# A change to a kernel

A Trainium2 kernel in raw Bass. Each change is traced through the code before it is run; then its result is given, and at the end why.

## The inputs

From the reference program:

~~~python
D_MODEL = 1024
BATCH = 1
SEQ = 512
DEPTH = 2
GRID_W = 64
CTX_LEN = 256
HEAD_DIM = 64
D_MIX = D_MODEL
W_SC = D_MIX // 4
W_CF = D_MIX // 4
W_GA = D_MIX // 4
W_WA = D_MIX - W_SC - W_CF - W_GA
N_HEADS_GA = W_GA // HEAD_DIM
N_KV_GA = N_HEADS_GA // 2
N_HEADS_WA = W_WA // HEAD_DIM
N_KV_WA = N_HEADS_WA // 2
SC_WIDTH = 3
CF_WIDTH = 31
WINDOW = 128
BLOCK = 128
ROPE_THETA = 10000.0
N_GROUPS = 4
N_PER_GROUP = 8
N_EXPERTS = N_GROUPS * N_PER_GROUP
TOP_K = 2
D_EXPERT = D_MODEL // 2
MOE_BLOCK = 128
NORM_EPS = 1e-6
NEG = -1e30
PROJ_SIZES = (W_SC, W_SC, W_SC, 2 * W_CF,
              W_GA, N_KV_GA * HEAD_DIM, N_KV_GA * HEAD_DIM,
              W_WA, N_KV_WA * HEAD_DIM, N_KV_WA * HEAD_DIM)
D_IN = sum(PROJ_SIZES)
kernel_name = 'hybrid_head_group_flow_block'
_drawn_inputs = setup_inputs
def setup_inputs(seed: int = 0) -> dict:
    key = jax.random.key(seed)
    ks = iter(jax.random.split(key, 27))
    L, D = DEPTH, D_MODEL
    def nrm(shape, scale):
        return jax.random.normal(next(ks), shape, jnp.float32) * scale
    def gain(shape):
        return 1.0 + nrm(shape, 0.05)
    return {
        'x': nrm((BATCH, SEQ, D), 1.0),
        'c': nrm((BATCH, D), 1.0),
        'ctx': nrm((BATCH, CTX_LEN, D), 1.0),
        'c_ctx': nrm((D,), 1.0),
        'mod_w': nrm((L, D, 6 * D), 0.5 * D ** -0.5),
        'mod_b': nrm((L, 6 * D), 0.02),
        'norm1_g': gain((L, D)),
        'norm2_g': gain((L, D)),
        'w_in': nrm((L, D, D_IN), D ** -0.5),
        'conv_a_w': nrm((L, SC_WIDTH, W_SC), SC_WIDTH ** -0.5),
        'conv_b_w': nrm((L, CF_WIDTH, W_CF), CF_WIDTH ** -0.5),
        'conv_b_b': nrm((L, W_CF), 0.02),
        'ln_b_g': gain((L, W_CF)),
        'ln_b_b': nrm((L, W_CF), 0.02),
        'qn_c_g': gain((L, HEAD_DIM)),
        'kn_c_g': gain((L, HEAD_DIM)),
        'qn_d_g': gain((L, HEAD_DIM)),
        'kn_d_g': gain((L, HEAD_DIM)),
        'sink_d': nrm((L, N_HEADS_WA), 0.5),
        'w_out': nrm((L, D_MIX, D), D_MIX ** -0.5),
        'rg_w': nrm((L, D, N_GROUPS), D ** -0.5),
        'rg_b': nrm((L, N_GROUPS), 0.01),
        're_w': nrm((L, D, N_EXPERTS), D ** -0.5),
        're_b': nrm((L, N_EXPERTS), 0.01),
        'e_gate': nrm((L, N_EXPERTS, D, D_EXPERT), D ** -0.5),
        'e_up': nrm((L, N_EXPERTS, D, D_EXPERT), D ** -0.5),
        'e_down': nrm((L, N_EXPERTS, D_EXPERT, D), D_EXPERT ** -0.5),
    }
def setup_inputs(seed=0):
    import zlib
    import numpy as np
    out = dict(_drawn_inputs(seed))
    spreads = {}
    factors = {'ctx': 2.824,
     'conv_b_b': 7.803,
     'ln_b_g': 5.269,
     'ln_b_b': 8.0,
     'qn_c_g': 8.0,
     'kn_c_g': 8.0,
     'qn_d_g': 8.0,
     'kn_d_g': 8.0,
     'sink_d': 8.0,
     'rg_b': 52.759,
     're_b': 6.211}
    for name, (base, spread) in spreads.items():
        noise = np.random.default_rng([zlib.crc32(name.encode()), seed]).standard_normal(out[name].shape)
        drawn = base * np.exp(spread * noise) if base else spread * noise
        out[name] = __import__('jax').numpy.asarray(drawn.astype(out[name].dtype))
    for name, factor in factors.items():
        out[name] = (out[name] * factor).astype(out[name].dtype)
    return out
~~~

## The kernel

This version passes the check below. Parts that the changes do not touch are left out, as marked.

~~~python
from contextlib import ExitStack
import concourse.bass as bass
from concourse import mybir
F32 = mybir.dt.float32
I32 = mybir.dt.int32
U32 = mybir.dt.uint32
ACT = mybir.ActivationFunctionType
ALU = mybir.AluOpType
AX = mybir.AxisListType
P = 128
D = 1024
KD = D // P
# ... lines 13 to 15 left out
XT, CT = S // P, C // P
NT = XT + CT
TOK = S + C
HD = 64
# ... lines 20 to 22 left out
NE = NG * NPG
DE = 512
B = 64
MAXB = NE + 2 * TOK // B
# ... lines 27 to 33 left out
for _name, _width in (("ident", P), ("ones", P), ("before", P), ("mask_prev", P), ("mask_next", P),
                      ("cos", XT * HD), ("sin", XT * HD), ("slot", 2 * B), ("limit", 2 * TOK // B // 2),
# ... lines 36 to 48 left out
SLOT = 4096
# ... lines 50 to 69 left out
def chunk_of(layer, step):
# ... lines 71 to 73 left out
    if kind == "conv":
        first = 768 if n >= 6 else 512 if n >= 4 else 0
        return "w_in", layer, first, 256 if first == 512 else 512
# ... lines 77 to 80 left out
        if chunk_of(layer, step) not in chunks:
# ... lines 82 to 100 left out
    before = sum(chunks_in(m, slot) + pieces_in(m, slot) for m in range(layer))
# ... lines 102 to 105 left out
def hybrid_flow_block(nc, x, ctx_tokens, conditions, consts, smalls, rows, w_mod, w_in, w_out, w_router,
                      e_gate, e_up, e_down, out):
    stack = ExitStack()
    with stack:
# ... lines 110 to 116 left out
        y_dram = [nc.dram_tensor(f"y_dram{l}", ((2 * (TOK, S)[l] + B) * 2, D // 2), F32, kind="Internal").ap() for l in range(DEPTH)]
        mod_part = [nc.dram_tensor(f"mod_part{l}", (4, 2, 4 * D), F32, kind="Internal").ap() for l in range(DEPTH)]
        mod_vec = [nc.dram_tensor(f"mod_vec{l}", (2, 4 * D), F32, kind="Internal").ap() for l in range(DEPTH)]
        ring = sb("ring", [P, SLOTS, SLOT])
        xres = sb("xres", [P, NT, D])
        r1 = sb("r1", [P, 6144])
        r2 = sb("r2", [P, 6144])
        r3 = sb("r3", [P, 6144])
        const = sb("const", [P, N_CONST])
        small = sb("small", [P, DEPTH, N_SMALL])
        row = sb("row", [P, DEPTH, N_ROW])
        cond = sb("cond", [P, KD, 32])
        mod_row = sb("mod_row", [P, 512])
        mod = sb("mod", [P, DEPTH, 2 * KD, 2])
        mod_in = sb("mod_in", [P, 256])
        amp = sb("amp", [P, 2, KD])
        ssq = sb("ssq", [P, NT])
        rstd = sb("rstd", [P, NT])
        ln_rstd = sb("ln_rstd", [P, NT])
        qk_sum = sb("qk_sum", [P, 8])
        qk_std = sb("qk_std", [P, 8])
        qk_rstd = sb("qk_rstd", [P, 8])
        inverse = mod_row[:, 0:2 * P].rearrange("p (b n) -> p b n", b=2)
        inv_rows = mod_row[:, 2 * P:3 * P]
        stat = sb("stat", [P, 4, 4])
        nsink = sb("nsink", [P, DEPTH, 4])
        router_w = sb("router_w", [P, KD, NG + NE])
        h1T = r1[:, :].rearrange("p (i k t) -> p i k t", i=NT, k=KD)
        kT_pad = r1[:, 0:3072].rearrange("p (g kv t) -> p g kv t", g=2, kv=2)
        prob = r1[:, 3072:4608].rearrange("p (b n) -> p b n", b=2)
        probT = r1[:, 4608:6144].rearrange("p (b n) -> p b n", b=2)
        h2T = r1[:, 0:2048].rearrange("p (b k t) -> p b k t", b=2, k=KD)
        h2_tok = r1[:, 2048:4096].rearrange("p (b n) -> p b n", b=2)
        scratch = r1[:, 4096:5120].rearrange("p (b n) -> p b n", b=2)
        catT = r2[:, :].rearrange("p (k t) -> p k t", k=8)
        glu_w = 15 + S + 15 + C + 15
        glu = r2[:, 3072:3072 + 2 * glu_w].rearrange("p (i t) -> p i t", i=2)
# ... lines 154 to 160 stand in the diff
        hid = r2[:, 5376:5632]
        hidT = r2[:, 5632:5888].rearrange("p (j h t) -> p j h t", j=2, h=2)
        y_rows = r3[:, 4608:5120]
        xn = r3[:, :].rearrange("p (i n) -> p i n", i=NT)
        v_tok = r3[:, 0:1536].rearrange("p (i n) -> p i n", i=NT)
        qT = r3[:, 1536:4608].rearrange("p (i t) -> p i t", i=4)
        kT = r3[:, 4608:6144].rearrange("p (i t) -> p i t", i=2)
        cx_w = 1 + S + 1 + C + 1
        cx = r3[:, 1536:1536 + 2 * cx_w].rearrange("p (i t) -> p i t", i=2)
        conv_a = r3[:, 4608:6144].rearrange("p (i t) -> p i t", i=2)
        g1_b = r3[:, 0:2048].rearrange("p (j n) -> p j n", j=2)
        amp2_b = r3[:, 2048:4096].rearrange("p (j n) -> p j n", j=2)
        sh2_b = r3[:, 4096:6144].rearrange("p (j n) -> p j n", j=2)
        g2_rows = r1[:, 4096:5120].rearrange("p (j n) -> p j n", j=2)
        g2_block = r1[:, 5120:5632]
        y_pair = [v.rearrange("p (c n) -> p c n", c=2) for v in (
            r1[:, 0:2048], r1[:, 2048:4096], r2[:, 0:2048], r2[:, 2048:4096], r2[:, 4096:6144], r3[:, 4096:6144])]
        def part(first, *dims):
# ... lines 179 to 185 stand in the diff
                v = v.rearrange("p (a b c) -> p a b c", a=dims[0], b=dims[1])
            return v
        def cst(name):
            a, n = CONST[name]
            return const[:, a:a + n]
        def sml(layer, name):
            a, n = SMALL[name]
            return small[:, layer, a:a + n]
        ident, ones = cst("ident"), cst("ones")
        blk_table = sb("blk_table", [1, NE + 1], I32)
        list_gather = sb("list_gather", [P, MAXB + 2], U32)
        list_scatter = sb("list_scatter", [P, MAXB + 1], U32)
        list_context = sb("list_context", [P, MAXB + 1])
        idx_gather = sb("idx_gather", [P, 1], U32)
        idx_scatter = sb("idx_scatter", [P, 1], U32)
        gates = sb("gates", [P, 2, NT])
        ps = stack.enter_context(nc.psum_tensor("ps", [P, 8, 512], F32))
        ps_flat = ps[:, :, :].rearrange("p b n -> p (b n)")
        consts_in = sem("consts_in")
        latents_in, context_in = sem("latents_in"), sem("context_in")
        slot_in = [sem(f"slot_in{s}_") for s in range(HELD * len(KINDS))]
        vec = sem("vector_step")
        act_step = sem("scalar_step")
        cond_ready = sem("cond_ready")
        mod_psum = sems("mod_psum")
        mod_rows, mod_turned, mod_ready = sem("mod_rows"), sem("mod_turned"), sem("mod_ready")
        xn_ready = sem("xn_ready")
        rms_std = sems("rms_std")
        h1_psum, h1_act, h1_vec = sem("h1_psum"), sem("h1_act"), sem("h1_vec")
        conv_psum, conv_act, conv_mul = sems("conv_psum"), sem("conv_act"), sem("conv_mul")
        pads_ready = sem("pads_ready")
        qkv_psum, qk_square, qk_sums, qk_stds = sem("qkv_psum"), sem("qk_square"), sem("qk_sums"), sem("qk_stds")
        qk_scaled, qk_ready, qkT_psum, qkT_ready = sem("qk_scaled"), sem("qk_ready"), sem("qkT_psum"), sem("qkT_ready")
        conv_done, ln_psum, ln_centred, ln_sq = sems("conv_done"), sem("ln_psum"), sem("ln_centred"), sem("ln_sq")
        ln_stds, ln_rstds, ln_done = sems("ln_stds"), sems("ln_rstds"), sems("ln_done")
        s_psum, neg_max, exp_done, sink_exp = sems("s_psum"), sems("neg_max"), sems("exp_done"), sems("sink_exp")
# ... lines 222 to 229 left out
        h2_ready, h2_stored = sems("h2_ready"), sems("h2_stored")
# ... lines 231 to 233 left out
        chosen, rank_psum, onehots, list_psum, route_done = (sems("chosen"), sems("rank_psum"), sems("onehots"),
                                                             sems("list_psum"), sems("route_done"))
        idx_copied, gathered, scattered = sems("idx_copied"), sems("gathered"), sems("scattered")
# ... lines 237 to 246 left out
        def tiles_of(layer):
            return NT if layer == 0 else XT
# ... lines 249 to 256 left out
        def early_tiles(layer):
            return tiles_of(layer) - 2
        def units_of(layer):
            return [(i, g, kv, r) for i in range(tiles_of(layer)) for g in range(2) for kv in range(2) for r in range(2)]
# ... lines 261 to 287 left out
        def slot_ap(slot):
            return ring[:, slot, :] if slot < SLOTS else late_slots[slot - SLOTS]
# ... lines 290 to 292 left out
        def _(sp):
            sp.dma_start(const[:, :], consts).then_inc(consts_in, 16)
            sp.dma_start(small[:, :, :], smalls.rearrange("l p n -> p l n")).then_inc(consts_in, 16)
            sp.dma_start(cond[:, :, :], conditions).then_inc(consts_in, 16)
            for layer in range(DEPTH):
                sp.dma_start(row[:, layer, :], rows[layer].partition_broadcast(P)).then_inc(consts_in, 16)
            matrices = {"mod": w_mod, "w_in": w_in, "w_out": w_out}
            def used(layer, j):
# ... lines 301 to 306 left out
                return out_psum[m], tiles_of(m) * (a // 512 + 1)
            def load_chunk(layer, j):
# ... lines 309 to 311 left out
                sp.dma_start(ring[:, slot, 0:KD * width], src).then_inc(slot_in[slot], 16)
            experts_of = {"gate": e_gate, "up": e_up, "down": e_down}
            def load_piece(layer, kind, third, e):
                src = experts_of[kind][layer, bass.ds(e, 1), :, :].rearrange("o p n -> p (o n)")
                slot = piece_slot(layer, kind, third)
                sp.dma_start(slot_ap(slot), src).then_inc(slot_in[slot], 16)
            def reload(layer, third, e):
                end = blocks_up_to(e - HELD)
                sp.wait_ge(gate_psum[layer], end)
                load_piece(layer, "gate", third, e)
                sp.wait_ge(up_psum[layer], end)
                load_piece(layer, "up", third, e)
                sp.wait_ge(y_psum[layer], end)
                load_piece(layer, "down", third, e)
            def broadcasts(layer, first, end, signal):
                done = bc_ready[signal][layer]
                for b in range(first, end):
                    n, dst, j = bc_list(layer)[b]
                    src = mod_vec[layer][j:j + 1, n * D:(n + 1) * D]
                    if dst is g2_rows:
                        sp.dma_start(dst[0:HD, j, :], src[:, 0:512].partition_broadcast(HD)).then_inc(done, 16)
                        sp.dma_start(dst[HD:P, j, :], src[:, 512:D].partition_broadcast(HD)).then_inc(done, 16)
                    else:
                        sp.dma_start(dst[:, j, :], src.partition_broadcast(P)).then_inc(done, 16)
            def blocks_up_to(e):
                return sp.value_load(blk_table[0:1, bass.ds(e + 1, 1)], min_val=1, max_val=MAXB)
            for layer in range(DEPTH):
                n_chunks = len(CHUNKS[layer])
                for j in range(n_chunks):
                    if j >= SLOTS:
                        sp.wait_ge(*used(layer, j - SLOTS))
                    elif layer:
                        kind, third = PIECES[j]
                        if kind == "gate":
                            end = blocks_up_to(NE // HELD * HELD + third)
                        sp.wait_ge({"gate": gate_psum, "up": up_psum, "down": y_psum}[kind][layer - 1], end)
                        if j == 1:
                            for i in range(tiles_of(layer - 1)):
                                sp.wait_ge(y_loaded[i], 16 * layer)
                    load_chunk(layer, j)
                tiles = tiles_of(layer)
                for n, (kind, third) in enumerate(PIECES):
                    if n < SLOTS:
                        sp.wait_ge(*used(layer, n_chunks + n - SLOTS))
# ... lines 356 to 366 stand in the diff
                        sp.wait_ge(o_psum[layer], len(units_of(layer)) // 2)
                        broadcasts(layer, 0, bc_before(layer, "sh2"), "g1")
                        broadcasts(layer, bc_before(layer, "sh2"), bc_before(layer, "g2"), "norm2")
                    if n == SLOTS:
                        sp.wait_ge(x_mid[layer], 2 * tiles)
                        broadcasts(layer, bc_before(layer, "g2"), len(bc_list(layer)), "g2")
                with sp.Fori(1, NE // HELD) as turn:
                    for third in range(HELD):
                        reload(layer, third, HELD * turn + third)
                for third in range(NE % HELD):
                    reload(layer, third, NE // HELD * HELD + third)
        @block.tensor
        def _(pe):
            def wait_chunk(layer, j):
                pe.wait_ge(slot_in[chunk_slot(layer, j)], 16 * chunk_turn(layer, j))
            def mod_sums(n):
                wait_chunk(0, chunk_index(0, ("mod", n)))
                if n >= 2:
                    pe.wait_ge(mod_rows, n - 1 if n <= MOD_CONV else n)
                w = chunk_ap(0, chunk_index(0, ("mod", n)))
                for k in range(2):
                    for g in range(4):
                        mm = pe.matmul(ps[32 * g:32 * g + 32, mod_bank(n), :], cond[:, 2 * g + k, :], w[:, 2 * g + k, :],
                                       start=(k == 0), stop=(k == 1), tile_position=(0, 32 * g))
                mm.then_inc(mod_psum[n // 12], 1)
            def mod_turn(n):
                pe.wait_ge(mod_rows, n + 1)
                for t in range(4):
                    at = 8 * turned_before(n) + 2 * t
                    mm = pe.matmul(ps[:, turned_bank(n), at:at + 2], mod_row[:, t * P:(t + 1) * P], cst("select"),
                                   start=True, stop=True)
                mm.then_inc(mod_turned, 1)
            def h1_transposes(layer, first, end):
                for i in range(first, end):
                    pe.wait_ge(xn_ready, NT * layer + i + 1)
                    if i >= 2:
                        pe.wait_ge(h1_act, h1_count(layer, False) + i - 1)
                        pe.wait_ge(h1_vec, h1_count(layer, True) + i - 1)
                    for k in range(KD):
                        at = i % 2 * 1024 + k * P
                        mm = pe.transpose(ps_flat[:, at:at + P], xn[:, i, k * P:(k + 1) * P], ident)
                    mm.then_inc(h1_psum, 1)
            def h1_slice_ready(k):
                if k in H1_BY_VECTOR:
                    pe.wait_ge(h1_vec, NT + H1_BY_VECTOR.index(k) + 1)
                else:
                    pe.wait_ge(h1_act, NT + H1_BY_SCALAR.index(k) + 1)
            def conv_projection(layer, ct):
                _, _, first, _ = chunk_of(layer, ("conv", ct))
# ... lines 416 to 425 left out
                col = ct * P - first
                for j, t0, tn in streams_of(layer):
                    for k in range(KD):
                        if layer == 0 and at == 0 and j == 0:
                            h1_slice_ready(k)
                        mm = pe.matmul(ps[:, (ct % 2) * 2 + j, 0:tn], w[:, k, col:col + P],
                                       h1T[:, t0 // P:(t0 + tn) // P, k, :], start=(k == 0), stop=(k == KD - 1))
                mm.then_inc(conv_psum[layer], 1)
# ... lines 434 to 444 left out
            def qkv_projection(layer, u):
# ... lines 446 to 457 left out
                for k in range(KD):
                    mm = pe.matmul(ps[:, 4 + u % 2, c0:512], h1T[:, i, k, :], chunk_ap(layer, n)[:, k, c0:512],
                                   start=(k == 0), stop=(k == KD - 1))
                mm.then_inc(qkv_psum, 1)
                if u >= (1 + QKV_AHEAD if layer else 1):
                    qk_transposes(layer, u - 1)
            def ln_sums(layer, which):
                if which == 0:
                    pe.wait_ge(conv_done[layer], 2 * len(streams_of(layer)))
                else:
                    pe.wait_ge(ln_sq, 2 * layer + 2)
                    for t in range(tiles_of(layer)):
                        for i in range(2):
                            mm = pe.matmul(ps[:, 2, t:t + 1], square[:, i, t * P:(t + 1) * P], ones[:, 0:1],
                                           start=(i == 0), stop=(i == 1))
                    mm.then_inc(ln_psum, 1)
                    return
                for j, t0, tn in streams_of(layer):
                    for i in range(2):
                        mm = pe.matmul(ps[:, 2 + j, 0:tn], ones, catT[:, 2 + i, t0:t0 + tn], start=(i == 0), stop=(i == 1))
                mm.then_inc(ln_psum, 1)
            def ln_spread(layer):
                pe.wait_ge(ln_rstds[layer], 1)
                for t in range(tiles_of(layer)):
                    mm = pe.transpose(ps_flat[:, 1024 + t * P:1024 + (t + 1) * P],
                                      ln_rstd[:, t:t + 1].to_broadcast([P, P]), ident)
                mm.then_inc(ln_psum, 1)
# ... lines 485 to 504 left out
            def attend(layer, u, unit, last_pT):
                i, group, kv, r = unit
                a, b = key_tiles(layer, group, i)
                tiles = list(range(a, b)) + list(range(XT, NT))
# ... lines 509 to 512 left out
                for n in range(len(tiles)):
                    at = 512 - w + n * P
                    mm = pe.transpose(ps_flat[:, 2048 + at:2048 + at + P], prob[:, u % 2, at:at + P], ident)
                mm.then_inc(pT_psum[layer], 1)
            def weigh(layer, pair, unit):
                i, group, kv, _ = unit
                a, b = key_tiles(layer, group, i)
                tiles = list(range(a, b)) + list(range(XT, NT))
# ... lines 521 to 524 left out
                for n, t in enumerate(tiles):
                    at = 512 - w + n * P
                    for r in range(2):
                        mm = pe.matmul(ps[r * HD:(r + 1) * HD, 6 + pair % 2, 0:P],
                                       v_tok[:, t, group * P + kv * HD:group * P + (kv + 1) * HD],
                                       probT[:, r, at:at + P], start=(n == 0), stop=(n == len(tiles) - 1),
# ... lines 531 to 555 left out
            def h2_transposes(layer, i):
                pe.wait_ge(h2_ready[layer], i + 1)
                if i >= 1:
                    pe.wait_ge(h2T_ready[layer], i)
                for k in range(KD):
                    mm = pe.transpose(ps_flat[:, 2048 + k * P:2048 + (k + 1) * P], h2_tok[:, i % 2, k * P:(k + 1) * P], ident)
                mm.then_inc(h2T_psum[layer], 1)
            def logits(layer, i):
# ... lines 564 to 566 left out
                for k in range(KD):
                    mm = pe.matmul(ps[:, 6 if i < early_tiles(layer) else 7, i * 36:(i + 1) * 36], h2T[:, i % 2, k, :], router_w[:, k, :],
                                   start=(k == 0), stop=(k == KD - 1))
                mm.then_inc(logit_psum[layer], 1)
            def out_projection(layer):
                tiles = tiles_of(layer)
                n0 = [c[0] for c in CHUNKS[layer]].index("w_out")
                for u in range(2 * tiles):
                    c, i = divmod(u, tiles)
                    if i == 0:
                        wait_chunk(layer, n0 + c)
                    if u < 2:
                        pe.wait_ge(ln_done[layer], 2)
                    else:
                        pe.wait_ge(out_read[layer], u - 1)
                    w = chunk_ap(layer, n0 + c)
                    for k in range(8):
                        mm = pe.matmul(ps[:, u % 2, :], catT[:, k, i * P:(i + 1) * P], w[:, k, :],
                                       start=(k == 0), stop=(k == 7))
                    mm.then_inc(out_psum[layer], 1)
                    if c == 1 and i >= 1:
                        h2_transposes(layer, i - 1)
                    if c == 1 and i >= 2:
                        logits(layer, i - 2)
                logits(layer, tiles - 2)
                h2_transposes(layer, tiles - 1)
                logits(layer, tiles - 1)
            def ranks(layer):
                tiles = tiles_of(layer)
                picked = part(0, NT, NE)
                earlier = part(1354, NT, NE)
                total = part(1546, NE)
                early = early_tiles(layer)
                for n, (a, b) in enumerate(((0, early), (early, tiles))):
                    pe.wait_ge(chosen[layer], n + 1)
                    pe.matmul(ps[:, 0, a * NE:b * NE], cst("before"), picked[:, a:b, :], start=True, stop=False)
                    pe.matmul(ps[:, 0, a * NE:b * NE], ones, earlier[:, a:b, :], start=False, stop=True)
                pe.matmul(ps[:, 1, 0:NE], ones, total, start=True, stop=True).then_inc(rank_psum[layer], 1)
            def lists(layer):
# ... lines 606 to 612 stand in the diff
                def in_transpose(j):
                    return pe.transpose(ps[:, 4, j * P:(j + 1) * P], xg[:, j * P:(j + 1) * P], ident)
                def in_transposes():
                    for j in range(3):
                        in_transpose(j)
                    in_transpose(3).then_inc(xgT_psum[layer], 1)
                def side_by_side(bank, width, x, w, k, first, last):
                    for g in range(2):
                        mm = pe.matmul(ps[g * B:(g + 1) * B, bank, 0:width], x, w[:, k, g * width:(g + 1) * width],
                                       start=(k == first), stop=(k == last), tile_position=(0, g * B))
                    return mm
                def weights_in(kind, third, turn):
                    first = 16 * piece_turn(layer, kind, third)
                    pe.wait_ge(slot_in[piece_slot(layer, kind, third)], first + 16 * turn)
                def expert(third, turn):
                    gate, up, down = [piece_ap(layer, kind, third) for kind in KINDS]
                    e = HELD * turn + third
                    first = pe.value_load(blk_table[0:1, bass.ds(e, 1)], min_val=0, max_val=MAXB)
                    end = pe.value_load(blk_table[0:1, bass.ds(e + 1, 1)], min_val=1, max_val=MAXB)
                    with pe.Fori(first, end) as q:
                        pe.wait_ge(xgT_ready[layer], q + 1)
                        weights_in("gate", third, turn)
                        for k in range(KD):
                            mm = side_by_side(0, DE // 2, xgT[:, k % 4, k // 4, :], gate, k, 0, KD - 1)
                        mm.then_inc(gate_psum[layer], 1)
                        weights_in("up", third, turn)
                        for k in range(KD):
                            mm = side_by_side(1, DE // 2, xgT[:, k % 4, k // 4, :], up, k, 0, KD - 1)
                        mm.then_inc(up_psum[layer], 1)
                        pe.wait_ge(gathered[layer], 16 * q + 32)
                        for j in range(3):
                            in_transpose(j)
                        for j in range(2):
                            pe.wait_ge(hid_ready[layer], 2 * q + j + 1)
                            pe.transpose(ps[:, 2 + 3 * j, 0:P], hid[:, j * P:(j + 1) * P], ident).then_inc(hidT_psum[layer], 1)
                            if j == 0:
# ... lines 649 to 655 left out
                        for k in (1, 3):
                            mm = side_by_side(3, D // 2, hidT[:, 1, k // 2, :], down, k, 0, 3)
                        mm.then_inc(y_psum[layer], 1)
                pe.wait_ge(gathered[layer], 16)
# ... lines 660 to 667 left out
            for layer in range(DEPTH):
# ... lines 669 to 706 left out
                pe.wait_ge(route_done[layer], 1)
                experts(layer)
        @block.vector
        def _(ve):
# ... lines 711 to 722 left out
            def mod_copy(layer, first, end, n, turned):
                ve.wait_ge(mod_turned, turned)
                bias = sml(layer, "mod_b")[:, 4 * first:4 * end].unsqueeze(2).to_broadcast([P, 4 * (end - first), 2])
                at = 8 * (4 * layer + first)
                nc.vector.tensor_tensor(mod[:, layer, 4 * first:4 * end, :],
                                        ps[:, n, at:at + 8 * (end - first)].rearrange("p (t j) -> p t j", j=2), bias,
# ... lines 729 to 916 left out
            def ln_root(layer):
                t = tiles_of(layer)
                ve.wait_ge(ln_stds[layer], 1)
                nc.vector.reciprocal(ln_rstd[:, 0:t], ln_rstd[:, 0:t]).then_inc(ln_rstds[layer], 1)
            def ln_scale(layer):
                n = tiles_of(layer) * P
# ... lines 923 to 974 left out
            def residual(layer, u):
                tiles = tiles_of(layer)
                c, i = divmod(u, tiles)
# ... lines 978 to 987 left out
            def norm2(layer, i):
# ... lines 989 to 997 left out
                own(nc.vector.scalar_tensor_tensor(out=h2_tok[:, i % 2, :], in0=xres[:, i, :], scalar=rstd[:, i:i + 1],
                                                   in1=amp2_b[:, j, :], op0=ALU.mult, op1=ALU.mult))
                settle()
                nc.vector.tensor_tensor(h2_tok[:, i % 2, :], h2_tok[:, i % 2, :], sh2_b[:, j, :],
                                        ALU.add).then_inc(h2_ready[layer], 1)
            def route_parts(layer):
                t = tiles_of(layer)
                return {"logit": part(192, NT, NG + NE), "tmp": part(408, NT, NE), "one": (part(600, NT, NE), part(792, NT, NE)),
                        "g_one": part(984, NT, NG), "g_tmp": part(1008, NT, NG), "best": part(1032, NT),
                        "index": part(1038, NT), "top": (part(1044, NT), part(1050, NT)), "ask": part(1062, NT, NG + 1),
                        "picked": part(0, NT, NE), "earlier": part(1354, NT, NE), "total": part(1546, NE)}
            def choose(layer, a, b):
                parts = route_parts(layer)
                picked, logit, tmp, ask = [parts[v][:, a:b, :] for v in ("picked", "logit", "tmp", "ask")]
                g_one, g_tmp = parts["g_one"][:, a:b, :], parts["g_tmp"][:, a:b, :]
                one = [v[:, a:b, :] for v in parts["one"]]
                best, index = parts["best"][:, a:b], parts["index"][:, a:b]
                top = [v[:, a:b] for v in parts["top"]]
                earlier, total = parts["earlier"], parts["total"]
                glog = logit[:, :, 0:NG]
                elog = logit[:, :, NG:NG + NE]
                t = b - a
                def wide(v, n):
                    return v.unsqueeze(2).to_broadcast([P, t, n])
                def over_tiles(v, n):
                    return v.unsqueeze(1).to_broadcast([P, t, n])
                def first_best(values, names, n, best_, hot, work):
                    own(nc.vector.tensor_reduce(best_, values, AX.X, ALU.max))
                    settle()
                    own(nc.vector.tensor_tensor(work, values, wide(best_, n), ALU.is_equal))
                    settle()
                    own(nc.vector.tensor_scalar(work, work, -1000.0, 1000.0, ALU.mult, ALU.add))
                    settle()
                    own(nc.vector.tensor_tensor(work, work, over_tiles(names, n), ALU.add))
                    settle()
                    own(nc.vector.tensor_reduce(index, work, AX.X, ALU.min))
                    settle()
                    own(nc.vector.tensor_tensor(hot, wide(index, n), over_tiles(names, n), ALU.is_equal))
                    settle()
                ve.wait_ge(logit_psum[layer], b)
                own(nc.vector.tensor_tensor(logit, ps[:, 6 if a == 0 else 7, a * 36:b * 36].rearrange("p (i n) -> p i n", n=36),
                                            over_tiles(row[:, layer, 4 * HD + 4:N_ROW], NG + NE), ALU.add))
                settle()
                first_best(glog, cst("slot")[:, 0:NG], NG, best, g_one, g_tmp)
                own(nc.vector.tensor_tensor(ask[:, :, 0:NG], glog, wide(best, NG), ALU.subtract))
                own(nc.vector.tensor_scalar(g_one, g_one, -1.0, -NEG, ALU.add, ALU.mult))
                settle()
                for i in range(t):
                    own(nc.vector.tensor_tensor(elog[:, i, :].rearrange("p (g e) -> p g e", g=NG),
                                                elog[:, i, :].rearrange("p (g e) -> p g e", g=NG),
                                                g_one[:, i, :].unsqueeze(2).to_broadcast([P, NG, NPG]), ALU.add))
                settle()
                first_best(elog, cst("slot")[:, 0:NE], NE, top[0], one[0], tmp)
                own(nc.vector.tensor_scalar(tmp, one[0], NEG, None, ALU.mult))
                settle()
                own(nc.vector.tensor_tensor(elog, elog, tmp, ALU.add))
                settle()
                first_best(elog, cst("slot")[:, 0:NE], NE, top[1], one[1], tmp)
                own(nc.vector.tensor_tensor(picked, one[0], one[1], ALU.add))
                settle()
                if a == 0:
                    own(nc.vector.memset(earlier[:, 0, :], 0.0))
                    settle()
                for i in range(a, b - 1 if a else b):
                    own(nc.vector.tensor_tensor(earlier[:, i + 1, :], earlier[:, i, :], parts["picked"][:, i, :], ALU.add))
                    settle()
                if a:
                    own(nc.vector.tensor_tensor(total, earlier[:, b - 1, :], parts["picked"][:, b - 1, :], ALU.add))
                nc.vector.tensor_tensor(ask[:, :, NG:NG + 1], top[1].unsqueeze(2), top[0].unsqueeze(2),
                                        ALU.subtract).then_inc(chosen[layer], 1)
            def route(layer):
                t = tiles_of(layer)
                parts = route_parts(layer)
                best = part(1032, NT)[:, 0:t]
                p_grp = part(1056, NT)[:, 0:t]
                answer = part(1092, NT, NG + 1)[:, 0:t, :]
                rank = part(1130, NT, NE)[:, 0:t, :]
                sizes = part(1322, NE).bitcast(I32)
                blocks = part(1738, NE)
                ends = part(1770, NE)
                starts = part(1802, NE)
                zeros = part(1834, NE)
                dest = part(1870, 2, NT)[:, :, 0:t]
                dest_q = part(1882, 2, NT)[:, :, 0:t]
                dest_r = part(1894, 2, NT)[:, :, 0:t]
# ... lines 1083 to 1093 stand in the diff
                    own(nc.vector.tensor_scalar(value[:, c, :], cst("token")[:, 0:t], float(c * t * P), None, ALU.add))
                ve.wait_ge(rank_psum[layer], 1)
                own(nc.vector.tensor_scalar(sizes, ps[:, 1, 0:NE], 1.0, float(B - 1), ALU.max, ALU.add))
                settle()
                own(nc.vector.tensor_scalar(sizes, sizes, 6, None, ALU.arith_shift_right))
                settle()
                own(nc.vector.tensor_copy(blocks, sizes))
                settle()
                own(nc.vector.tensor_tensor_scan(ends, blocks, zeros, 0.0, ALU.add, ALU.add))
                settle()
                own(nc.vector.tensor_tensor(starts, ends, blocks, ALU.subtract))
                settle()
                own(nc.vector.scalar_tensor_tensor(out=rank, in0=starts.unsqueeze(1).to_broadcast([P, t, NE]), scalar=float(B),
                                                   in1=ps[:, 0, 0:t * NE].rearrange("p (i n) -> p i n", n=NE),
                                                   op0=ALU.mult, op1=ALU.add))
                settle()
                own(nc.vector.tensor_tensor(spread, both, rank.unsqueeze(1).to_broadcast([P, 2, t, NE]), ALU.mult))
                settle()
                own(nc.vector.tensor_reduce(dest, spread, AX.X, ALU.add))
                settle()
                own(nc.vector.tensor_copy(int_a, dest))
                settle()
                own(nc.vector.tensor_scalar(int_b, int_a, 6, None, ALU.arith_shift_right))
                own(nc.vector.tensor_scalar(int_a, int_a, B - 1, None, ALU.bitwise_and))
                settle()
                own(nc.vector.tensor_copy(dest_q, int_b))
                own(nc.vector.tensor_copy(dest_r, int_a))
                settle()
                for a in range(2 * t):
                    c, i = divmod(a, t)
                    own(nc.vector.tensor_scalar(hot_r[:, a, :], cst("slot"), dest_r[:, c, i:i + 1], None, ALU.is_equal))
                    nc.vector.tensor_scalar(hot_q[:, a, :], cst("slot")[:, 0:B], dest_q[:, c, i:i + 1], value[:, c, i:i + 1],
                                            ALU.is_equal, ALU.mult).then_inc(onehots[layer], 1)
                own(nc.vector.tensor_copy(blk_table[0:1, 0:NE], starts[0:1, :]))
                own(nc.vector.tensor_copy(blk_table[0:1, NE:NE + 1], ends[0:1, NE - 1:NE]))
                ve.wait_ge(route_exp[layer], 1)
                own(nc.vector.tensor_reduce(p_grp, answer[:, :, 0:NG], AX.X, ALU.add))
                own(nc.vector.tensor_scalar(best.unsqueeze(2), answer[:, :, NG:NG + 1], 1.0, None, ALU.add))
                settle()
                own(nc.vector.tensor_tensor(best, best, p_grp, ALU.mult))
                settle()
                own(nc.vector.reciprocal(gates[:, 0, 0:t], best))
# ... lines 1136 to 1144 stand in the diff
                settle()
                own(nc.vector.scalar_tensor_tensor(out=twice, in0=ps[:, 2, 0:B], scalar=2.0, in1=empty, op0=ALU.mult, op1=ALU.add))
                settle()
                own(nc.vector.scalar_tensor_tensor(out=list_gather[:, 0:MAXB + 2], in0=twice[:, 0:MAXB + 2], scalar=half2[:, 0:1],
                                                   in1=second[:, 0:MAXB + 2], op0=ALU.add, op1=ALU.add))
                nc.vector.tensor_scalar(list_scatter[:, 0:MAXB + 1], twice[:, 0:MAXB + 1], half2[:, 0:1], None,
                                        ALU.add).then_inc(route_done[layer], 1)
                if layer == 0:
                    own(nc.vector.tensor_tensor(empty, twice, second, ALU.add))
                    settle()
                    own(nc.vector.tensor_scalar(list_context[:, 0:MAXB + 1], empty[:, 0:MAXB + 1], float(2 * S + 2), None, ALU.is_ge))
                settle()
            def experts(layer):
                blocks = ve.value_load(blk_table[0:1, NE:NE + 1], min_val=1, max_val=MAXB)
                def turn_in():
                    nc.vector.tensor_copy(xgT[:, :, :, :].rearrange("p j h t -> p (j h t)"),
                                          ps[:, 4, :]).then_inc(xgT_ready[layer], 1)
                def product(q):
                    ve.wait_ge(silu_ready[layer], q + 1)
                    ve.wait_ge(up_psum[layer], q + 1)
                    for j in range(2):
                        nc.vector.tensor_tensor(hid[:, j * P:(j + 1) * P], silu[:, j * P:(j + 1) * P],
                                                ps[:, 1, j * P:(j + 1) * P], ALU.mult).then_inc(hid_ready[layer], 1)
                    ve.wait_ge(hidT_psum[layer], 2 * q + 1)
                    nc.vector.tensor_copy(hidT[:, 0, :, :].rearrange("p h t -> p (h t)"),
                                          ps[:, 2, 0:P]).then_inc(hidT_ready[layer], 1)
                    ve.wait_ge(xgT_psum[layer], q + 2)
                    turn_in()
                def weighted(q):
                    if layer == 0:
                        nc.vector.tensor_copy(qk_sum[:, 0:1], list_context[:, bass.ds(q, 1)]).then_inc(g2_ready[layer], 1)
                        ve.wait_ge(g2_ready[layer], 2 * q + 1)
                        nc.vector.scalar_tensor_tensor(out=g2_block, in0=g2_rows[:, 1, :], scalar=qk_sum[:, 0:1],
                                                       in1=g2_rows[:, 0, :], op0=ALU.mult, op1=ALU.add).then_inc(g2_ready[layer], 1)
                        ve.wait_ge(g2_ready[layer], 2 * q + 2)
                def rows_out(q):
# ... lines 1181 to 1207 left out
            for layer in range(DEPTH):
# ... lines 1209 to 1242 left out
                tiles = tiles_of(layer)
                for u in range(2 * tiles):
                    if u > tiles:
                        norm2(layer, u - tiles - 1)
                    residual(layer, u)
                norm2(layer, tiles - 1)
                choose(layer, 0, early_tiles(layer))
                choose(layer, early_tiles(layer), tiles)
                route(layer)
                experts(layer)
                if layer == DEPTH - 1:
                    for i in range(tiles):
                        combine(layer, i)
        @block.scalar
        def _(ac):
# ... lines 1258 to 1312 left out
            def conv_copies(layer, tiles):
                for ct in tiles:
# ... lines 1315 to 1349 left out
            def ln_roots(layer):
                t = tiles_of(layer)
# ... lines 1352 to 1404 left out
            def norm2(layer, i):
                tiles = tiles_of(layer)
                ac.wait_ge(x_mid[layer], tiles + i + 1)
# ... lines 1408 to 1418 left out
            def experts(layer):
                ac.wait_ge(route_done[layer], 1)
# ... lines 1421 to 1434 left out
                rows = 4 * tiles_of(layer) * P
                ac.wait_ge(consts_in, 80)
                ac.wait_ge(scattered[layer], 16 * blocks)
                ac.wait_ge(gathered[layer], 16 * blocks + 32)
                ac.wait_ge(xgT_ready[layer], blocks + 1)
                for i in range(tiles_of(layer)):
# ... lines 1441 to 1444 left out
            for layer in range(DEPTH):
# ... lines 1446 to 1476 left out
                tiles = tiles_of(layer)
                for i in range(tiles):
# ... lines 1479 to 1481 left out
                store_h2T(layer, tiles - 1)
                ac.wait_ge(chosen[layer], 2)
                nc.scalar.activation(part(1092, NT, NG + 1)[:, 0:tiles, :], part(1062, NT, NG + 1)[:, 0:tiles, :],
# ... lines 1485 to 1487 left out
        def _(po):
# ... lines 1489 to 1497 left out
            for layer in range(DEPTH):
                tiles = tiles_of(layer)
                if layer:
                    po.wait_ge(logit_psum[layer - 1], tiles_of(layer - 1))
# ... lines 1502 to 1521 left out
                for i in range(tiles):
                    po.wait_ge(h2_ready[layer], i + 1)
# ... lines 1524 to 1527 left out
                po.wait_ge(route_done[layer], 1)
                def gather(q):
                    nc.gpsimd.tensor_copy(idx_gather[:, :], list_gather[:, bass.ds(q, 1)]).then_inc(idx_copied[layer], 1)
                def gather_go():
                    po.indirect_dma_start(out=xg, out_offset=None, in_=h2_dram[layer],
                                          in_offset=bass.IndirectOffsetOnAxis(ap=idx_gather[:, 0:1], axis=0),
                                          bounds_check=2 * tiles * P - 1, oob_is_err=False).then_inc(gathered[layer], 16)
                def scatter(q):
                    nc.gpsimd.tensor_copy(idx_scatter[:, :], list_scatter[:, bass.ds(q, 1)]).then_inc(idx_copied[layer], 1)
                def scatter_go():
                    po.indirect_dma_start(out=y_dram[layer], in_=y_rows, in_offset=None,
                                          out_offset=bass.IndirectOffsetOnAxis(ap=idx_scatter[:, 0:1], axis=0),
                                          bounds_check=4 * tiles * P - 1, oob_is_err=False).then_inc(scattered[layer], 16)
# ... lines 1541 to 1569 left out
                po.wait_ge(gathered[layer], count_in)
                if layer == DEPTH - 1:
                    for i in range(tiles):
# ... lines 1573 to 1575 left out
def shape_constants():
# ... lines 1577 to 1597 left out
    put("slot", np.arange(2 * B) % B)
    put("limit", B * np.arange(CONST["limit"][1]))
    put("token", p + P * np.arange(NT) + 1)
    put("slot_row", p % B)
    put("half", p // B)
# ... lines 1603 to 1623 left out
    for layer in range(DEPTH):
# ... lines 1625 to 1654 left out
~~~

## The check

Each version is built for the chip and then run in the instruction-level simulator with its race detector on. The run must end, and the outputs must be finite and agree with the reference within bounds. A version can fail by a data race, a semaphore race, a deadlock, NaN or inf, wrong values, a read of memory that it has not written, or a refusal by the build. The simulator fills memory that was never written with NaN and refuses most reads of bytes that still belong to an earlier tile. The race detector takes semaphore waits and drains, with what follows from them, as order. Queue order serves between TensorE's matmuls and transposes, except in the row-tile case below; on another engine it does not order a compute instruction's write after an earlier compute instruction's read, whatever the distance. It also counts as data races, when nothing orders them, two engines on one PSUM bank and 32-partition quadrant, reads included; two matmuls from different row tiles of one tiling mode into one bank and quadrant; and two Pool instructions in which different Q7 cores both read or both write the same 16 partitions, the cores being counted from each operand's start partition. A wait on an engine's compute instruction covers its earlier compute instructions. Most reads of SBUF or PSUM bytes last written under another tensor's name are refused, padding included.

## Change 1, to the kernel above

~~~diff
--- before.py
+++ after.py
@@ -154,7 +154,11 @@
         square = r2[:, 3072:3072 + 1536].rearrange("p (i t) -> p i t", i=2)
         qk = r2[:, 4704:5088]
         qk_tmp = r2[:, 5088:5472]
-        late_slots = [r2[:, 0:SLOT], r1[:, 0:SLOT], r3[:, 0:SLOT]]
+        late_slots = [r2[:, 0:SLOT], r3[:, 0:SLOT], r1[:, 0:SLOT]]
+        hot_r = r2[:, 4608:6144].rearrange("p (a r) -> p a r", a=2 * NT)
+        hot_q = r1[:, 5120:5888].rearrange("p (a q) -> p a q", a=2 * NT)
+        spread_all = r2[:, 4608:4608 + 2 * NT * NE].rearrange("p (c i n) -> p c i n", c=2, i=NT)
+        list_tmp = r1[:, 5888:5888 + 3 * B + 1]
         xg = r2[:, 4096:4608]
         xgT = r2[:, 4608:5120].rearrange("p (j h t) -> p j h t", j=4, h=2)
         silu = r2[:, 5120:5376]
@@ -179,7 +183,7 @@
             n = 1
             for d in dims:
                 n *= d
-            v = r3[:, first:first + n]
+            v = r3[:, 4096 + first:4096 + first + n]
             if len(dims) == 2:
                 v = v.rearrange("p (a b) -> p a b", a=dims[0])
             if len(dims) == 3:
@@ -356,11 +360,10 @@
                     elif n == SLOTS:
                         sp.wait_ge(out_psum[layer], 2 * tiles)
                     elif n == SLOTS + 1:
+                        sp.wait_ge(h2_ready[layer], tiles)
+                    else:
                         sp.wait_ge(logit_psum[layer], tiles)
                         sp.wait_ge(h2_stored[layer], 16 * tiles)
-                    else:
-                        sp.wait_ge(route_done[layer], 1)
-                        sp.wait_ge(gathered[layer], 16)
                     load_piece(layer, kind, third, third)
                     if n == 3:
                         sp.wait_ge(mod_vec_ready, 16 * (layer + 1))
@@ -606,7 +609,7 @@
                 n = 2 * tiles_of(layer)
                 for a in range(n):
                     pe.wait_ge(onehots[layer], a + 1)
-                    mm = pe.matmul(ps[:, 2, 0:B], part(2048, 12, 2 * B)[:, a, :], part(3584, 12, B)[:, a, :],
+                    mm = pe.matmul(ps[:, 2, 0:B], hot_r[:, a, :], hot_q[:, a, :],
                                    start=(a == 0), stop=(a == n - 1))
                 mm.then_inc(list_psum[layer], 1)
             def experts(layer):
@@ -1083,11 +1086,9 @@
                 int_a = part(1906, 2, NT).bitcast(I32)[:, :, 0:t]
                 int_b = part(1918, 2, NT).bitcast(I32)[:, :, 0:t]
                 value = part(1930, 2, NT)[:, :, 0:t]
-                hot_r = part(2048, 12, 2 * B)
-                hot_q = part(3584, 12, B)
                 both = part(600, 2, NT, NE)[:, :, 0:t, :]
-                spread = part(2048, 2, NT, NE)[:, :, 0:t, :]
-                half2 = part(4544, 1)
+                spread = spread_all[:, :, 0:t, :]
+                half2 = list_tmp[:, 3 * B:3 * B + 1]
                 own(nc.vector.memset(zeros, 0.0))
                 own(nc.vector.tensor_scalar(half2, cst("half"), -2.0, None, ALU.add))
                 for c in range(2):
@@ -1136,9 +1137,9 @@
                 settle()
                 own(nc.vector.tensor_tensor(gates[:, 1, 0:t].unsqueeze(2), gates[:, 0, 0:t].unsqueeze(2),
                                             answer[:, :, NG:NG + 1], ALU.mult))
-                empty = part(4352, B)
-                second = part(4416, B)
-                twice = part(4480, B)
+                empty = list_tmp[:, 0:B]
+                second = list_tmp[:, B:2 * B]
+                twice = list_tmp[:, 2 * B:3 * B]
                 ve.wait_ge(list_psum[layer], 1)
                 own(nc.vector.tensor_scalar(empty, ps[:, 2, 0:B], 0.0, 16384.0, ALU.is_equal, ALU.mult))
                 own(nc.vector.tensor_scalar(second, ps[:, 2, 0:B], float(t * P + 1), float(-2 * t * P), ALU.is_ge, ALU.mult))
~~~

### Trace

1. The hunks, in order:
   - Hunk 1: `late_slots` becomes [r2, r3, r1], each [0:4096]. New names are `hot_r` = r2[4608:6144], `hot_q` = r1[5120:5888], `spread_all` = r2[4608:4992] and `list_tmp` = r1[5888:6081].
   - Hunk 2: `part(first, ...)` moves from r3[first] to r3[4096 + first].
   - Hunk 3 (SP queue): piece SLOTS + 1 now waits `h2_ready[layer]` >= tiles. The last piece waits `logit_psum` and `h2_stored`. The waits on `route_done` and `gathered` go.
   - Hunk 4: the matmuls of `lists` read `hot_r` and `hot_q`; bank 2 is unchanged.
   - Hunk 5: in `route`, `spread` and `half2` come from the new names, and the part-based hot tables go.
   - Hunk 6: `empty`, `second` and `twice` come from `list_tmp`.

2. Sizes. With NT = 6 and B = 64, `hot_r` is 12*128 = 1536 columns, ending at 6144. `hot_q` is 12*64 = 768, ending at 5888. `spread_all` is 2*6*32 = 384. `list_tmp` is 193, ending at 6081. The highest remaining part is `value`, 1930 + 12 = 1942, so r3 ends at 6038, inside 6144. The views are SBUF columns starting at partition 0 and no allocation grows. Sizes close.

3. Piece 7 into r3[0:4096]. This covers `g1_b` (0:2048) and `amp2_b` (2048:4096). Is the last reader done? Vector's `residual` calls precede the final `norm2`, and the `amp2_b` read precedes the `sh2_b` add that carries `.then_inc(h2_ready[layer], 1)`. The wait for tiles (6, then 4) covers both, since a wait on a compute instruction covers its engine's earlier compute instructions. The part tables now sit above 4096, so the load does not meet them. Closed by `sp.wait_ge(h2_ready[layer], tiles)`.

4. Piece 8 into r1[0:4096]. This is `h2T` and `h2_tok`. The readers are the logits matmuls (waited through `logit_psum` = tiles), the transposes of `h2_tok` (earlier on PE) and the stores (`h2_stored` at 16*tiles). It is the same pair of waits that guarded r1 before. `list_tmp` and `hot_q` lie above 4096, so the removed `route_done` wait has nothing left to protect here. It closes. The new waits do not depend on the expert loop, so no cycle appears.

5. The new tables in r2 and r1. r2[4608:6144] was the tail of `catT`, read by `out_projection`. `choose(layer, early, tiles)` waits `logit_psum` >= tiles, and those matmuls follow every out-projection matmul on PE, so `spread` written in `route` is after them. `hot_r` is written over `spread` only after the reduce into `dest` and several `settle()` calls. `xg` is r2[4096:4608], disjoint. `xgT`, `silu` and `hid` overlap `hot_r` but are written after `route_done`, which follows `list_psum`, hence the last read of `hot_r`. r1[5120:6144] last held `probT`, read by PE matmuls earlier than the logits. `g2_block` (r1[5120:5632]) is written in `weighted`, after `list_psum`. The SP broadcasts of `g2_rows` reach r1[4096:5120] only. All close on the printed lines.

6. The moved `part` region, r3[4096:6144], lies exactly over `sh2_b`: j = 0 is r3[4096:5120] and j = 1 is r3[5120:6144]. `sh2_b` is read by the last instruction of `norm2`, `nc.vector.tensor_tensor(h2_tok[:, i % 2, :], h2_tok[:, i % 2, :], sh2_b[:, j, :], ALU.add).then_inc(h2_ready[layer], 1)`. No `settle()` follows it in `norm2`. The vector queue then runs `choose(layer, 0, early_tiles(layer))`. Its first instructions are `ve.wait_ge(logit_psum[layer], b)` and the write of `logit`, part(192) = r3[4288...]. Is that write ordered after the last `sh2_b` read? Only the `logit_psum` wait can order it.

7. Layer 0: tiles = 6, early = 4. `logit_psum` = 4 comes from logits(3), issued at c = 1, i = 5 after h2_transposes(4), which waited `h2_ready` >= 5. So norm2 of tiles 0 to 4 is covered and tile 5 is not. The write is 4*36 = 144 columns, r3[4288:4432], in the j = 0 half. Tile 5 is a context tile; the line that sets j is left out, but j counts the two streams, so its read would be r3[5120:6144], disjoint. The `settle()` after the logit write then waits an instruction later than norm2(5) and covers it. Layer 0 closes under that reading.

8. Layer 1: tiles = XT = 4, early = 2. In `out_projection` the order on PE at c = 1 is as follows.
   - i = 2: h2_transposes(1), logits(0).
   - i = 3: h2_transposes(2), waiting `h2_ready` >= 3, then logits(1), which raises `logit_psum` to 2.
   - After the loop: logits(2), h2_transposes(3), which waits `h2_ready` >= 4, and logits(3).

   So `logit_psum` >= 2 proves `h2_ready` >= 3, meaning norm2 of tiles 0, 1 and 2. norm2(3) is not covered. All four tiles belong to the latent stream, so norm2(3) reads `sh2_b[:, 0, :]` = r3[4096:5120]. The write of `logit[:, 0:2, :]` is 72 columns, r3[4288:4360], inside that read.

9. Does anything else order the pair? The last `settle()` in norm2(3) stands before the `sh2_b` add, so it covers only the `amp2_b` multiply. The `h2_ready` increment of the add is not waited by the vector engine before `choose`. The left-out lines of `logits` (564 to 566) come before logits(1)'s matmuls; a wait on `h2T_ready` there for tile 1 would reach no further than tile 1's copy. On the vector queue a write after an earlier read has no order from the queue in the race detector. The Trainium skill's VectorE page likewise says the DRAIN is a start-to-start gap and not a data-visibility fence. The suspicion stands.

10. Was this pair clean at the old address? There, logit was r3[192...], over `g1_b`, whose last read in `residual` precedes norm2(3)'s `settle()`. That settle covered it, so the fault comes from the move itself.

11. The rest of the moved region. Later part writes follow the `settle()` after the logit write and so are ordered after norm2(3). Scalar's write of `answer` (r3[5188...]) waits `chosen` >= 2. `y_rows` (r3[4608:5120]) overlaps part 512 to 1024. Its writer is left out, but its rows need expert results, which depend on `route_done`, after vector's last use of those columns. These add no further fault.

12. Weighing. Indexing, sizes and the swapped loads hold. One unordered pair is left: in layer 1, norm2(3)'s read of r3[4096:5120] against the first `choose` write at r3[4288:4360]. It depends on no value and is absent from the layer 0 pass only because the halves differ. The race detector should report it. The values would probably be right in queue order, so the failure is expected as a data race on SBUF.

Verdict before the run: it fails with a data race (chance of passing: 8 in 100).

### Result

The version read memory that it had not written, or went out of bounds.

~~~text
RuntimeError: Attempt to read data for sbuf tensor blk_table (id: 28) accessed memory that's uninitialized
~~~

## Trying a fix

The message names `blk_table`, read while unwritten; its id 28 is only the tensor's id. `route` first writes the table with the two `tensor_copy` lines before `route_exp`. The change removed `sp.wait_ge(route_done[layer], 1)` from the last piece. That wait guarded more than the slot: after the piece loop, `reload` calls `blocks_up_to`, whose `value_load` reads the table. SP now passes `logit_psum` and `h2_stored`, both reachable before `route` runs. Step 4 missed this reader. The repair can supply `route_done` before the loop over `turn`; there it guards every reload and leaves the last piece early. The other printed readers of blocks follow `route_done`. The missing order in step 8 is mended too: `choose` waits for `h2_ready` >= `tiles`.

~~~diff
--- before.py
+++ after.py
@@ -374,4 +374,5 @@
                         sp.wait_ge(x_mid[layer], 2 * tiles)
                         broadcasts(layer, bc_before(layer, "g2"), len(bc_list(layer)), "g2")
+                sp.wait_ge(route_done[layer], 1)
                 with sp.Fori(1, NE // HELD) as turn:
                     for third in range(HELD):
@@ -1248,4 +1249,5 @@
                     residual(layer, u)
                 norm2(layer, tiles - 1)
+                ve.wait_ge(h2_ready[layer], tiles)
                 choose(layer, 0, early_tiles(layer))
                 choose(layer, early_tiles(layer), tiles)
~~~

`route_done` comes on a vector instruction after both table copies, so SP reads written values. Routing needs none of the expert reloads that follow the wait, so no cycle appears. The vector wait counts exactly one increment per `norm2`, all issued before it, and orders the last `sh2_b` read before the `logit` write. The removed wait on `gathered` and the left-out users of the moved columns remain the risk; the printed lines show no further clash, so a pass is likely. Chance of passing: 80 in 100.

The patched version passed the check.

The pass confirms that the uninitialised read is gone. It does not prove the vector wait, which no run tested alone, and the patched version was not run on a chip. Both hunks cure by order; the last piece still loads early, and only the reloads wait for routing. The vector wait could also stand in `choose`, before its `logit` write.

## Why change 1 failed

A cross-engine dependency needs a wait (the Trainium skill's architecture overview: engines synchronise only through semaphores). Before the change, the wait ahead of the last piece's load ordered the table reads too, since SP runs the loop after it. A chip could be harmed too (not run): SP could take stale block counts, and then overwrite expert weights still in use or wait on a wrong count.

The trace in hindsight. Step 4 went wrong. It says "the removed `route_done` wait has nothing left to protect here", having looked only at the bytes that piece 8 overwrites, as if a wait guarded only the load beneath it. `reload`, `blocks_up_to` and the table's write in `route` were all printed. Step 12's "One unordered pair is left" and its forecast of a data race as the failure fall with it.

The race of steps 6 to 9 follows from the printed code, provided that the left-out lines, those of `logits` among them, add no wait that orders the pair. No run shows it: the failing run stopped on the table read, and the patched version already has the wait that orders the pair. It was a second fault, wrongly ranked first, since the table read comes in layer 0 and the race in layer 1.

To carry over. When a change removes a semaphore wait, list everything the same queue does after it, register loads from tables included, and find what still orders each access that the wait had ordered: reads after their writers, and writes after earlier reads and writes.
